# A change to a kernel

A Trainium2 kernel in raw Bass. Each change is traced through the code before it is run; then its result is given, and at the end why.

## The inputs

From the reference program:

~~~python
D_MODEL = 1024
BATCH = 1
SEQ = 512
DEPTH = 1
DEC_BATCH = 8
DEC_SEQ = 1
PAST_LEN = 4096
PAGE_SIZE = 128
HEAD_DIM = 64
NSA_HEADS = 8
NSA_KV_HEADS = 2
NSA_GROUP = NSA_HEADS // NSA_KV_HEADS
NSA_WIDTH = NSA_HEADS * HEAD_DIM
CMP_BLOCK = 32
CMP_STRIDE = 16
CMP_UNITS = CMP_BLOCK // CMP_STRIDE
SEL_BLOCK = 64
N_SELECT = 16
WINDOW = 512
DIFF_HEADS = 8
DIFF_QK_DIM = 32
DIFF_V_DIM = 2 * DIFF_QK_DIM
DIFF_WIDTH = DIFF_HEADS * DIFF_V_DIM
MIX_WIDTH = NSA_WIDTH + DIFF_WIDTH
KV_COLS = 2 * NSA_KV_HEADS * HEAD_DIM
DIFF_QK_COLS = DIFF_HEADS * 2 * DIFF_QK_DIM
PROJ_COLS = NSA_WIDTH + 3 * KV_COLS + 3 * NSA_HEADS + NSA_WIDTH + 2 * DIFF_QK_COLS + 2 * DIFF_WIDTH
ROPE_THETA = 500000.0
ROT_FRACTION = 4
Q_BLOCK = 128
NSA_Q_BLOCK = 64
NORM_EPS = 1e-6
NEG_INF = -1e30
FORCE_SCORE = 1e9
kernel_name = 'hymba_nsa_diffattn_decode_step'
~~~

The reference program's inputs, by name, type and shape:

~~~text
x_prompt: float32 [1, 512, 1024]
x_sample: float32 [8, 1, 1024]
cache_nsa_cmp_kv: float32 [1, 320, 128, 2, 2, 64]
cache_nsa_sel_kv: float32 [1, 320, 128, 2, 2, 64]
cache_diff_k: float32 [1, 320, 128, 8, 2, 32]
cache_diff_v: float32 [1, 320, 128, 8, 64]
state_nsa_win_kv: float32 [1, 8, 512, 2, 2, 64]
page_table: int32 [8, 32]
norm_w: float32 [1, 1024]
w_in: float32 [1, 1024, 3864]
nsa_q_norm: float32 [1, 64]
nsa_kc_norm: float32 [1, 64]
nsa_ks_norm: float32 [1, 64]
nsa_kw_norm: float32 [1, 64]
cmp_pos_k: float32 [1, 32, 64]
cmp_w1_k: float32 [1, 32, 64, 64]
cmp_w2_k: float32 [1, 64, 64]
cmp_pos_v: float32 [1, 32, 64]
cmp_w1_v: float32 [1, 32, 64, 64]
cmp_w2_v: float32 [1, 64, 64]
diff_q_norm: float32 [1, 32]
diff_k_norm: float32 [1, 32]
lambda_q1: float32 [1, 32]
lambda_k1: float32 [1, 32]
lambda_q2: float32 [1, 32]
lambda_k2: float32 [1, 32]
diff_out_norm: float32 [1, 64]
w_out: float32 [1, 1024, 1024]
~~~

## The kernel

This version passes the check below. Parts that the changes do not touch are left out, as marked.

~~~python
import numpy as np
import concourse.bass as bass
from concourse import mybir
from contextlib import ExitStack
F32 = mybir.dt.float32
I32 = mybir.dt.int32
ALU = mybir.AluOpType
ACT = mybir.ActivationFunctionType
AX = mybir.AxisListType
P = 128
D_MODEL, SEQ, DEC = 1024, 512, 8
PAST, PAGE, N_POOL = 4096, 128, 320
# ... lines 13 to 16 left out
TILES = SEQ // P
CHUNK, NCHUNK = 512, 8
COLS = CHUNK * NCHUNK
LP = 8
# ... lines 21 to 31 left out
C_QD, C_KD, C_QN = 0, 512, 1024
# ... lines 33 to 79 left out
    add = np.where(cand < N_CAND, 2 * ((cand + 1) % 2) + (bg % 2)[:, None], 0)
# ... lines 81 to 85 left out
    at, cols = 0, []
# ... lines 87 to 100 left out
    cut = np.cumsum([512, 256, 256, 256, 24, 512, 512, 512, 512, 512])[:-1]
# ... lines 102 to 149 left out
def program(nc, src, dst):
    ctx = ExitStack()
    with ctx:
# ... lines 153 to 179 left out
        proj = sb("proj", [P, TILES, COLS])
# ... lines 181 to 183 left out
        xn = sb("xn", [P, 4096])
        small8 = sb("small8", [P, 2048])
        banks = ctx.enter_context(nc.psum_tensor("banks", [P, 8, 512], F32))
        xt_flat = xt[:, :, :].rearrange("p k n -> p (k n)")
        def const(name):
            at, n = CONST_COLS[name]
            return consts[:, at:at + n]
        d_weights, own_rows, own_weights = work[:, 0:64], work[:, 64:72], work[:, 72:80]
        lam_work = work[:, 80:144]
        ident = const("ident")
        rope = const("rope").rearrange("p (t n) -> p t n", t=TILES + 1)
        ropec = const("ropec").rearrange("p (t n) -> p t n", t=2)
# ... lines 196 to 200 left out
        cmp_home = {0: proj[:, :, C_KVC:COLS], 1: ring[:, 0:8192].rearrange("p (t n) -> p t n", t=TILES)}
# ... lines 202 to 208 left out
        kc_n = xn[:, 0:2048].rearrange("p (b n) -> p b n", b=DEC)
        vc_n = xn[:, 2048:4096].rearrange("p (b n) -> p b n", b=DEC)
        kc_tmp = proj[:, :, C_VD:COLS]
        scores = wide[:, 0:PAST + 1]
        def kc_t(b):
            at = C_ZD + 256 * (b % 2)
            return proj[:, b // 2, at:at + 256]
        p_cmp = xn[0:64, 0:256]
        p_cmp_t = xn[:, 256:384].rearrange("p (n m) -> p n m", n=2)
        group_p = xn[:, 384:640].rearrange("p (n g m) -> p n g m", n=2, g=8)
        group_one = xn[:, 640:672].rearrange("p (n m) -> p n m", n=2)
        imp, mine = xn[:, 672:796], xn[:, 796:804]
        rank, rank2, slot_row = xn[:, 804:812], xn[:, 812:820], xn[:, 820:836]
        own = xn[:, 1024:1088].rearrange("p (j g) -> p j g", g=8)
        pairs = xn[:, 1088:1088 + 8 * N_CAND].rearrange("p (j i) -> p j i", i=N_CAND)
        chosen = xn[:, 1600:1600 + 8 * N_TOP].rearrange("p (s j) -> p s j", j=8)
        cmp_rows, win_rows = xn[:, 1720:1976], xn[:, 0:256]
        pos_w1 = xn[:, 0:2048].rearrange("p (k h l e) -> p k h l e", k=2, h=2, l=LP)
        pos_sum = xn[:, 2048:2176].rearrange("p (k e) -> p k e", k=2)
# ... lines 228 to 235 left out
        gates, new_gates = proj[:, :, C_G:C_G + 24], sample[:, C_G:C_G + 24]
        out_stats = stats[0:DEC, TILES, 0:DH]
        p_rows = proj[:, :, C_KVC:C_G].rearrange("p t (u n) -> p t u n", u=8)
        w1_again = proj[:, :, C_VD:COLS]
        win_kt = xn[:, :].rearrange("p (b n) -> p b n", b=DEC)
        win_v = xn[:, :].rearrange("p (b k n) -> p b k n", b=DEC, k=4)
# ... lines 242 to 244 left out
        p_turned_n = xn[:, :].rearrange("p (c k n) -> p c k n", c=4, k=TILES)
        c_exp = proj[:, :, C_KVC:C_KVC + 256].rearrange("p t (g n) -> p g t n", g=2)
# ... lines 247 to 251 left out
        def p_vc_block(r):
            return proj[:, r, C_PAD + 8:C_PAD + 8 + P]
        def z_t(k):
            return proj[:, :, C_ZN + P * k:C_ZN + P * k + P]
# ... lines 256 to 260 left out
        head_cols = const("blk64")[:, 48:80]
# ... lines 262 to 270 left out
        def s(name):
            if name not in S:
                S[name] = sem(name)
            return S[name]
# ... lines 275 to 280 left out
                self.eng.wait_ge(self.sem, self.n)
        def bc(ap, n, at):
            return ap.unsqueeze(at).broadcast_to(list(ap.shape[:at]) + [n] + list(ap.shape[at:]))
        CHUNKS = NCHUNK
# ... lines 285 to 295 stand in the diff
        def turn_number(name):
            return TURNS.index(name)
        def turn_home(name):
            at = {"qd": C_QD, "kd": C_KD, "qn": C_QN, "kv": C_KVC, "ks": C_KS, "kw": C_KW}
            col = C_ZN + P * int(name[1:]) if name[0] == "z" else at[name[:2]] + (P * int(name[2:]) if len(name) > 2 else 0)
            return proj[:, :, col:col + P]
# ... lines 302 to 319 left out
        V_ROUNDS = [j for j in range(DUOS) for _ in range(int(j not in V_NONE) + int(j in V_MORE))]
        def v_steps(j):
            return [V_EARLY + n for n, at in enumerate(V_ROUNDS) if at == j]
# ... lines 323 to 334 left out
        def step(name):
            return next(at.index(name) + 1 for at in STEPS.values() if name in at)
        def sel_step(n, name):
            return n * next(len(at) for at in STEPS.values() if name in at) + step(name)
        def page_dmas(eng, kind, cache, at, to, done):
# ... lines 340 to 342 left out
            for g, pg in enumerate(numbers):
                rows = cache[bass.ds(pg, 1), :, :].rearrange("o p n -> (o p) n")
                eng.dma_start(to(g), rows).then_inc(done, 16)
# ... lines 346 to 352 left out
        def sel_ranked(eng, kind, q, first, last, done="sel_in"):
# ... lines 354 to 359 left out
        def sel_fixed(eng, kind, b, done="sel_in"):
            halves = src["sel_cache"][:, :, :].rearrange("(a h g) k n -> a h k g n", h=2, g=2)
            for t in range(2):
                _, (at,) = nc.values_load_multi_w_load_instructions(
                    pages[0:1, bass.ds(b * PAGES + (PAGES - 1) * t, 1)], engines=[kind], min_val=0, max_val=N_POOL - 1,
                    skip_runtime_bounds_check_because="the DMA checks its own address")
                eng.dma_start(sel_kv[64 * t:64 * t + 64, 2 * (b % 4):2 * (b % 4) + 2, 0, :],
# ... lines 367 to 373 stand in the diff
            def load_w(c):
                sp.dma_start(w_ring[:, c % 2, :, 0:width(c)], src["w_in"][c, :, :].rearrange("p (k n) -> p k n", k=KC)[:, :, 0:width(c)]
                             ).then_inc(s(w_turn(c)[0]), 16)
            def load_k(n):
# ... lines 378 to 440 left out
            for v in range(64):
# ... lines 442 to 451 left out
                if v == SEL_MORE:
                    sp.wait_ge(s("sel_tensor"), sel_step(0, "sel_valued"))
                if SEL_MORE <= v < SEL_MORE + N_TOP:
                    n = SEL_FIRST + v - SEL_MORE
                    sel_ranked(sp, mybir.EngineType.SP, 13, n, n + 1)
                if v in (W_OUT_AT, W_OUT_AT + 2):
                    c = (v - W_OUT_AT) // 2
# ... lines 459 to 467 left out
            for n, t in enumerate((2, 3, 0, 1)):
# ... lines 469 to 473 left out
                sp.dma_start(dst["y_p"][t * P:(t + 1) * P, :], proj[:, t, at:at + 1024]).then_inc(s("stored"), 16)
# ... lines 475 to 481 left out
        def _(pe):
            mm, tr = nc.tensor.matmul, nc.tensor.transpose
            for k in range(KC):
                pe.wait_ge(s("x_scaled"), k + 1)
                pe.wait_ge(s(f"first_in{k}"), 32)
                for t in range(TILES):
                    last = mm(banks[:, FIRST_BANKS[t], :], xt[:, k, P * t:P * t + P], w_ring[:, 0, k, :],
# ... lines 489 to 491 left out
            def new_projection(c):
# ... lines 493 to 496 left out
                for m in range(2):
                    for j in range(4):
                        last = mm(banks[32 * j:32 * j + DEC, 5, 0:width(c)], xt[:, j + 4 * m, SEQ:SEQ + DEC],
                                  w_ring[:, c % 2, j + 4 * m, 0:width(c)], start=m == 0, stop=m == 1, tile_position=(0, 32 * j))
                last.then_inc(s("new_proj_ready"), 1)
            def first_layer(b):
# ... lines 503 to 508 left out
                rows = cmp_home[int(b == 1)].rearrange("p t (g k h l n) -> p k h l t g n", g=8, k=2, h=2, l=LP)
                for kv in range(2):
                    for lp in range(LP):
                        for half in range(2):
                            for g in range(2):
                                to = banks[64 * g:64 * g + 64, kv, 1 - half:1 - half + UNITS].rearrange("p (t b n) -> p t b n", t=TILES, b=8)
                                last = mm(to, w1[:, kv, half, lp, :], rows[:, kv, g, lp, :, :, :], start=lp + half == 0,
                                          stop=lp == LP - 1 and half == 1, tile_position=(0, 64 * g), skip_group_check=True)
# ... lines 517 to 535 left out
            def k_step(n):
# ... lines 537 to 543 left out
                for j in range(4):
                    last = mm(banks[32 * j:32 * j + 32, 6 + i % 2, :], q_blk[:, j, b, :],
                              k_ring[:, n % 4, :, P * j:P * j + P], start=b == 0, stop=b == DEC - 1,
                              tile_position=(0, 32 * j))
# ... lines 548 to 550 left out
                    own = bass.AP(tensor=consts, offset=CONST_COLS["ident"][0] + 4 * g,
                                  ap=[[consts.shape[1], P], [40, 4], [1, GRP]])
# ... lines 553 to 555 left out
            def turn_blocks(name):
# ... lines 557 to 566 left out
                last.then_inc(s("turned"), 1)
# ... lines 568 to 613 left out
            for i in range(16):
# ... lines 615 to 630 left out
                if i == 1:
                    pe.wait_ge(s("normed"), 1)
# ... lines 633 to 642 left out
                if i == 4:
                    pe.wait_ge(s("turned_kept"), turn_number("kc3") + 1)
# ... lines 645 to 657 left out
                if i == 5:
                    pe.wait_ge(s("cmp_vector"), step("cmp_probs"))
                    for nt in range(2):
                        last = tr(banks[:, 2, 256 + 64 * nt:256 + 64 * nt + 64], p_cmp[:, P * nt:P * nt + P], ident[0:64, 0:64])
                    last.then_inc(s("cmp_tensor"), 1)
                    pe.wait_ge(s("normed"), 2)
                    turn_blocks("kd0")
                    turn_blocks("kd1")
                if i == 6:
                    pe.wait_ge(s("cmp_vector"), step("group_probs"))
                    for nt in range(2):
                        mm(banks[:, 2, 0:2 * N_CAND], group_p[:, nt, :, :].rearrange("p g m -> p (g m)"),
                           const("overlap")[:, 124 * nt:124 * nt + 124], start=nt == 0, stop=nt == 1)
                    for half in range(2):
                        for nt in range(2):
                            for m in range(4):
                                last = mm(banks[32 * m:32 * m + 32, 2, P + P * half:2 * P + P * half], p_cmp_t[:, nt, 32 * half:32 * half + 32],
                                          vc_n[:, 4 * half + m, P * nt:P * nt + P], start=nt == 0, stop=nt == 1, tile_position=(0, 32 * m))
# ... lines 676 to 679 left out
                if i == 7:
# ... lines 681 to 684 left out
                    mm(banks[0:1, 2, 0:2 * P], ones[:, 0:1], spread[:, :], start=True, stop=True).then_inc(s("index_spread"), 1)
                    turn_blocks("kd2")
                    turn_blocks("kd3")
                if i == 8:
                    pe.wait_ge(s("turned_kept"), turn_number("kv1") + 1)
                    pe.wait_ge(s("w1_again_in"), 16)
                    pe.wait_ge(s("new_proj_used"), 7)
                    for kv in range(2):
                        for lp in range(LP):
                            for half in range(2):
                                for g in range(2):
                                    at = 256 + 64 * kv + 1 - half
                                    last = mm(banks[64 * g:64 * g + 64, 5, at:at + P_UNITS].rearrange("p (t u) -> p t u", t=TILES),
                                              w1_again[:, 2 * kv + half, HD * lp:HD * lp + HD], p_rows[:, :, :, 16 * kv + 8 * g + lp],
                                              start=lp + half == 0, stop=lp == LP - 1 and half == 1, tile_position=(0, 64 * g),
                                              skip_group_check=True)
                    last.then_inc(s("p_compressed"), 1)
                    pe.wait_ge(s("normed"), 3)
                    turn_blocks("qn0")
                    turn_blocks("qn1")
                if i == 9:
                    pe.wait_ge(s("p_hid"), 1)
                    mm(banks[0:32, 5, 0:P], p_hid[:, 0, :], w2[:, 0, :], start=True, stop=True, tile_position=(0, 0))
                    for r in range(GRP):
                        last = mm(banks[32 * r:32 * r + 32, 5, P:2 * P], p_hid[:, 1, :], w2[:, 1, :], start=True, stop=True,
                                  tile_position=(0, 32 * r))
# ... lines 711 to 713 left out
                if i == 10:
                    pe.wait_ge(s("p_kc_normed"), 1)
                    tr(banks[:, 5, 448:480], p_kc, ident[0:32, 0:32]).then_inc(s("p_kc_turned"), 1)
                if i == 11:
                    pe.wait_ge(s("win_vector"), step("win_key_placed"))
                    pe.wait_ge(s("index_ready"), 1)
                    for m in range(4):
                        for half in range(2):
                            b = 4 * half + m
                            last = mm(banks[32 * half:32 * half + 32, 2, :], q_nsa[:, b, 32 * half:32 * half + 32], win_kt[:, b, :],
                                      start=m == 0, stop=m == 3, tile_position=(0, 32 * half))
                    last.then_inc(s("win_tensor"), 1)
                    pe.wait_ge(s("normed"), 4)
                    turn_blocks("ks")
                    turn_blocks("kw")
                if i == 12:
                    pe.wait_ge(s("scores_kept"), 8)
                    for t in range(TILES):
                        for r in range(GRP):
                            for g in range(2):
                                last = mm(banks[:, 6 + g, 32 * (4 * t + r):32 * (4 * t + r) + 32],
                                          proj[64 * g:64 * g + 64, t, C_QN + P * r:C_QN + P * r + P], p_kc_t[64 * g:64 * g + 64, :],
                                          start=True, stop=True, tile_position=(64 * g, 0))
# ... lines 737 to 741 left out
                if i == 14:
                    pe.wait_ge(s("win_vector"), step("win_probs"))
                    for kt in range(4):
                        last = tr(banks[:, 2, 64 * kt:64 * kt + 64], p_win[:, P * kt:P * kt + P], ident[0:64, 0:64])
                    last.then_inc(s("win_tensor"), 1)
                    pe.wait_ge(s("c_probs"), 1)
                    for g in range(2):
                        for t in range(TILES):
                            last = tr(banks[:, 6 + g, P * t:P * t + P], c_exp[:, g, t, :], ident)
# ... lines 751 to 756 left out
                    for g in range(PAGES):
                        if g % 8 == 0 and g >= 16:
                            pe.wait_ge(s("probs_kept"), g // 8 - 1)
                        last = mm(banks[:, 6 + (g // 8) % 2, 64 * (g % 8):64 * (g % 8) + 64], scores[:, P * g:P * g + P], d_weights,
# ... lines 761 to 763 left out
                if i == 15:
                    pe.wait_ge(s("new_proj_used"), 8)
                    mm(banks[0:DEC, 5, 0:DH], own_rows, own_weights, start=True, stop=True).then_inc(s("own_weighted"), 1)
                    turn_blocks("z6")
                    turn_blocks("z7")
            def v_step(v):
# ... lines 770 to 773 left out
                for i in range(4):
                    last = mm(banks[32 * i:32 * i + 32, 7, :], probs_t[:, 4 * st + i, 32 * (b // 4):32 * (b // 4) + 32],
                              k_ring[:, st % 4, i, :], start=st == 0, stop=st == 7, tile_position=(0, 32 * i))
                last.then_inc(s("v_used"), 1)
            pe.wait_ge(s("probs_kept"), 4)
            for v in range(V_EARLY):
# ... lines 780 to 782 left out
            for half in range(2):
                for kt in range(4):
                    for m in range(4):
                        last = mm(banks[32 * m:32 * m + 32, 6, P * half:P * half + P], p_win_t[:, kt, 32 * half:32 * half + 32],
                                  win_v[:, 4 * half + m, kt, :], start=kt == 0, stop=kt == 3, tile_position=(0, 32 * m))
            last.then_inc(s("win_tensor"), 1)
            def scores_of(j):
# ... lines 790 to 794 left out
                    pe.wait_ge(s("turned_kept"), N_TURNS)
                for c in range(2):
                    if kind < 2:
                        at, q, k, rows = 64 * kind + 32 * c, C_QD + P * r, C_KD + P * r, 32
# ... lines 799 to 805 stand in the diff
                pe.wait_ge(s("scaled"), j + 1)
                if kind >= 2:
                    pe.wait_ge(s("scaled_first"), nsa_rounds(j))
                if kind != 1 and copies_before(j, 0):
# ... lines 810 to 812 left out
                for c in range(2):
                    if kind < 2 and c == 1:
                        break
                    for k in range(t + 1):
                        last = tr(banks[:, 4 + (kind if kind < 2 else c), P * k:P * k + P], e_slot(j, c)[:, P * k:P * k + P], ident)
                last.then_inc(s("turned_p"), 1)
            def values(m):
# ... lines 820 to 828 left out
                for k in range(keys):
                    c0 = P if k == keys - 1 else 0
                    for h in range(2):
                        mm(banks[64 * h:64 * h + 64, 6, c0:256], proj[:, k, C_VD + P * r + 64 * h:C_VD + P * r + 64 * h + 64],
                                  p_turned_d(h)[:, k, c0:256], start=k == 0, stop=k == keys - 1, tile_position=(0, 64 * h),
                           skip_group_check=True)
                for br, at in ((0, C_VS), (1, C_VW)):
                    for k in range(keys):
                        c0 = P if k == keys - 1 else 0
                        for g in range(2):
                            mm(banks[64 * g:64 * g + 64, 6, 256 + c0:512], proj[:, k, at + 64 * g:at + 64 * g + 64],
                               p_turned_n[:, 2 * br + g, k, c0:256], start=br + k == 0, stop=False, tile_position=(0, 64 * g),
                               skip_group_check=True)
                for g in range(2):
                    last = mm(banks[64 * g:64 * g + 64, 6, 256:512].rearrange("p (t n) -> p t n", t=2), p_vc_block(r)[:, 64 * g:64 * g + 64],
                              proj[:, 2 * tp:2 * tp + 2, C_KVC + P * g:C_KVC + P * g + P], start=False, stop=True,
                              tile_position=(0, 64 * g), skip_group_check=True)
                last.then_inc(s("pv_n"), 1)
            def pick():
                pe.wait_ge(s("v_added"), DEC)
                for half in range(2):
                    for m in range(4):
                        own = const("diag").rearrange("p (b m h) -> p m b h", b=4, m=4)[:, m, :, :]
                        at = 32 * half + 8 * m
                        last = mm(banks[:, 7, at:at + 8].rearrange("p (b h) -> p b h", b=4), v_own(half)[:, P * m:P * m + P], own,
                                  start=True, stop=True)
                last.then_inc(s("v_picked"), 1)
            def out_sums(half):
# ... lines 857 to 860 left out
                for r in range(GRP):
                    last = mm(banks[32 * r:32 * r + 32, 6 - half, 0:256], head_cols, squares(r), start=True, stop=True,
                              tile_position=(0, 32 * r))
                last.then_inc(s("out_summed"), 1)
            def out_spread(half, pair):
# ... lines 866 to 869 left out
                for r in (2 * pair, 2 * pair + 1):
                    if half + r > 0:
                        pe.wait_ge(s("out_spread"), GRP * half + r)
                    mm(spread_at(half, r), head_rows[32 * r:32 * r + 32, :], out_scale[32 * r:32 * r + 32, :],
                       start=True, stop=True, tile_position=(32 * r, 0)).then_inc(s("out_spread"), 1)
            def out_block(t, k):
                at = C_QN + P * k if k < 4 else C_QD + P * (k - 4)
                return proj[:, t, at:at + P]
            def y_step(n):
# ... lines 879 to 888 left out
                last = mm(banks[:, 6, :], out_block(t, k), w_out[:, k, 512 * c:512 * c + 512], start=k == 0, stop=k == KC - 1)
                if k == KC - 1:
                    last.then_inc(s("y_out"), 1)
            def turn_new_out():
                pe.wait_ge(s("o_diff_kept"), 1)
                for r in range(GRP):
                    for br in range(4):
                        of = o_parts[:, br, :, r] if br < 3 else o_diff[:, r, :]
                        last = mm(banks[32 * br:32 * br + DEC, 7, P * r:P * r + P], of, ident, start=True, stop=True,
                                  tile_position=(0, 32 * br))
                last.then_inc(s("new_out_turned"), 1)
            def sel_scores(n):
                pe.wait_ge(s("sel_vector"), sel_step(n, "sel_placed"))
                pe.wait_ge(s("pv_d_kept"), SEL_AT[n] // 8)
                pe.wait_ge(s("pv_n_kept"), SEL_AT[n] // 8)
                for q in (0, 4, 1, 5, 2, 6, 3, 7):
                    last = mm(banks[32 * (q // 4):32 * (q // 4) + 32, 6, :], q_sel[:, 8 * n + q, :], sel_kv[:, q, :, 0:64],
                              start=q % 4 == 0, stop=q % 4 == 3, tile_position=(0, 32 * (q // 4)))
                last.then_inc(s("sel_tensor"), 1)
            def sel_turn_max(n):
                pe.wait_ge(s("sel_vector"), sel_step(n, "sel_row_max"))
                mm(banks[64:65, 6, 0:64], small[0:64, 0:1], ident[0:64, 0:64], start=True, stop=True,
                   tile_position=(0, 64)).then_inc(s("sel_tensor"), 1)
            def sel_turn_back(n):
                pe.wait_ge(s("sel_vector"), sel_step(n, "sel_max_paired"))
                mm(banks[64:128, 6, 64:65], sel_line[0:1, 0:64], ones[0:1, 0:1], start=True, stop=True,
                   tile_position=(0, 64)).then_inc(s("sel_tensor"), 1)
            def sel_sums(n):
                pe.wait_ge(s("sel_exps"), n + 1)
                mm(banks[64:128, 6, 72:73], const("pair")[0:64, 0:64], small[0:64, 2:3], start=True, stop=True,
                   tile_position=(0, 64)).then_inc(s("sel_tensor"), 1)
            def sel_turn_probs(n):
                pe.wait_ge(s("sel_vector"), sel_step(n, "sel_probs"))
                for m in range(SP_SLOTS):
                    last = tr(banks[0:64, 6, 64 * m:64 * m + 64], p_sel[:, 64 * m:64 * m + 64], ident[0:64, 0:64])
                last.then_inc(s("sel_tensor"), 1)
            def sel_values(n):
                pe.wait_ge(s("sel_vector"), sel_step(n, "sel_probs_kept"))
                pe.wait_ge(s("sel_new_in"), 64 * (n + 1))
                for qh in range(2):
                    for m in range(SP_SLOTS):
                        for i in range(4):
                            last = mm(banks[32 * i:32 * i + 32, 6, 128 + 64 * qh:192 + 64 * qh], p_sel_t[:, m, :],
                                      sel_kv[:, 4 * qh + i, m, 64:128], start=m == 0, stop=m == SP_SLOTS - 1, tile_position=(0, 32 * i))
                last.then_inc(s("sel_tensor"), 1)
            def sel_turn_out(n):
                pe.wait_ge(s("sel_vector"), sel_step(n, "sel_values_kept"))
                for qh in range(2):
                    for g in range(2):
                        own = bass.AP(tensor=consts, offset=CONST_COLS["ident"][0] + 36 * g + 16 * qh,
                                      ap=[[consts.shape[1], P], [72, 2], [1, GRP]])
                        last = mm(banks[64 * g:64 * g + 64, 6, 256 + 8 * qh:264 + 8 * qh], sel_rows[qh], own,
                                  start=True, stop=True, tile_position=(0, 64 * g))
                last.then_inc(s("sel_tensor"), 1)
            for j in range(DUOS + 5):
                for n in range(2):
                    if j == SEL_AT[n] + 5:
# ... lines 946 to 948 left out
                if j == NORM_AT:
                    out_sums(0)
                if j in (NORM_AT + 2, NORM_AT + 4):
                    out_spread(0, (j - NORM_AT) // 2 - 1)
# ... lines 953 to 959 stand in the diff
                    last.then_inc(s("win_tensor"), 1)
                if j >= 11 and j % 8 == 3:
                    m = j // 8 - 1
                    if m == 5:
# ... lines 964 to 966 left out
                    if m in (SEL_AT[0] // 8, SEL_AT[1] // 8):
                        pe.wait_ge(s("sel_vector"), sel_step(0 if m == SEL_AT[0] // 8 else 1, "sel_out_kept"))
# ... lines 969 to 980 left out
                for n in range(2):
                    if j == SEL_AT[n]:
                        sel_scores(n)
                    if j == SEL_AT[n] + 1:
                        sel_turn_max(n)
                    if j == SEL_AT[n] + 2:
                        sel_turn_back(n)
                    if j == SEL_AT[n] + 3:
                        sel_sums(n)
                    if j == SEL_AT[n] + 4:
                        sel_turn_probs(n)
                    if j == SEL_AT[n] + 5:
                        sel_turn_out(n)
            def y_part(t, k):
                for c in range(2):
                    last = mm(banks[:, 2 * t + c, :], out_block(t, k), w_out[:, k, 512 * c:512 * c + 512], start=k == 0, stop=k == KC - 1)
# ... lines 997 to 1013 left out
            for k in range(KC):
                last = tr(banks[:, 7, DEC * k:DEC * k + DEC], sample[:, P * k:P * k + P], ident[0:DEC, 0:DEC])
# ... lines 1016 to 1019 left out
            for c in range(2):
                for m in range(2):
                    for i in range(4):
                        last = mm(banks[32 * i:32 * i + DEC, 6 + c, :], new_o_t[:, i + 4 * m, :], w_out[:, i + 4 * m, 512 * c:512 * c + 512],
                                  start=m == 0, stop=m == 1, tile_position=(0, 32 * i))
# ... lines 1025 to 1029 left out
        def _(act):
# ... lines 1031 to 1038 left out
            def keep_tile(n):
                c, t = n // TILES, n % TILES
                act.wait_ge(s("proj_ready"), n + 1)
                if n == 12:
                    act.wait_ge(s("normed"), 2)
                of = banks[:, FIRST_BANKS[t] if c == 0 else 3 + n % 2, 0:width(c)]
# ... lines 1045 to 1051 stand in the diff
                last.then_inc(s("proj_kept"), 1)
            def sigmoids(b):
                act.wait_ge(s("pre_ready"), b + 1)
                if b > 0:
# ... lines 1056 to 1063 left out
            def keep_turn(name):
                n = turn_number(name)
                of = banks[:, n % 2, :]
                act.wait_ge(s("turned"), n + 1)
                if name[:2] == "kc":
                    h = int(name[2:])
                    A(proj[:, h, C_ZD:C_ZD + 512], of, ACT.Copy).then_inc(s("turned_kept"), 1)
                elif name[:2] == "kv":
                    act.wait_ge(s("turned"), turn_number("kv1") + 1)
# ... lines 1073 to 1085 left out
            def roots(c):
                at, n = ((0, 16), (16, 16), (32, 8), (40, 4))[c]
                act.wait_ge(s("head_means"), c + 1)
# ... lines 1089 to 1118 left out
            for i in range(16):
# ... lines 1120 to 1177 left out
                if i == 14:
                    act.wait_ge(s("c_turned"), 1)
                    for g in range(2):
                        A(proj[:, :, C_KVC + P * g:C_KVC + P * g + P], banks[:, 6 + g, :].rearrange("p (t n) -> p t n", t=TILES),
# ... lines 1182 to 1230 left out
            def keep_y(p):
                t, c = 2 + p % 2, p // 2
                act.wait_ge(s("y_out"), p + 1)
                A(proj[:, t, C_ZN + 512 * c:C_ZN + 512 * c + 512], banks[:, 6, :], ACT.Copy).then_inc(s("y_kept"), 1)
            for j in range(DUOS + 5):
# ... lines 1236 to 1252 left out
                if j == SEL_AT[0] + 6:
                    act.wait_ge(s("sel_tensor"), sel_step(0, "sel_valued"))
                if SEL_AT[0] + 6 <= j < SEL_AT[0] + 19:
                    for n in range(2 * (j - SEL_AT[0] - 6), 2 * (j - SEL_AT[0] - 5)):
                        sel_ranked(act, mybir.EngineType.Activation, 14 + n // N_TOP, SEL_FIRST + n % N_TOP, SEL_FIRST + n % N_TOP + 1)
                for n in range(2):
                    if j == SEL_AT[n] + 2:
# ... lines 1260 to 1267 left out
        def _(dve):
# ... lines 1269 to 1271 left out
            def rotate(x, table, half, heads, rows, t1, t2):
                cc = bc(table[0:rows, 0:2 * half], heads, 1)
                s1 = bc(table[0:rows, 2 * half:3 * half], heads, 1)
                s2 = bc(table[0:rows, 3 * half:4 * half], heads, 1)
# ... lines 1276 to 1291 left out
            def norm_heads(of, st, c, tmp, rows, table):
                at, n, d, _, weights = HEADS[c]
                x = heads_of(of, c)
                L(V.tensor_tensor(x, x, st[:, at:at + n].unsqueeze(2).broadcast_to([rows, n, d]), ALU.mult))
                for h, m, w in weights:
                    y = x[:, h:h + m, :]
                    last = V.tensor_tensor(y, y, bc(params[0:rows, w:w + d], m, 1), ALU.mult)
                L(last)
                table, half = (table[:, 32:48], 4) if d == DQ else (table[:, 0:32], 8)
                return rotate(x, table, half, n, rows, tmp[:, 0:2 * half * n].rearrange("p (h n) -> p h n", h=n),
# ... lines 1302 to 1307 left out
            def means_of(c, tmp):
                for t in range(TILES):
                    dve.wait_ge(s("proj_kept"), 4 * c + t + 1)
                    last = mean_squares(proj[:, t, :], stats[:, t, :], c, tmp)
                last.then_inc(s("head_means"), 1)
            def norm_of(c, tmp):
                dve.wait_ge(s("head_roots"), c + 1)
                invert(stats[:, 0:TILES, :], c)
                for t in range(TILES):
                    last = norm_heads(proj[:, t, :], stats[:, t, :], c, tmp, P, rope[:, t, :])
                    if t < TILES - 1:
                        L(last)
                last.then_inc(s("normed"), 1)
# ... lines 1321 to 1378 left out
                hidden(pre, sig[:, :, 0:NCMP], hid, NCMP).then_inc(s("hid_ready"), 1)
            def keep_scores(i):
                dve.wait_ge(s("k_used"), 8 * i + 8)
                if i == 4:
# ... lines 1383 to 1388 stand in the diff
                rows = slice(32 * cc, 32 * cc + 32)
                to = bass.AP(tensor=small8, offset=32 * cc * 2048 + cc, ap=[[2048, 32], [256, 4], [36, 8]])
                last = V.tensor_copy(to, banks[rows, 5, 0:32].rearrange("p (n b) -> p n b", b=DEC))
            last.then_inc(s("q_placed"), 1)
# ... lines 1393 to 1398 left out
            norm_of(0, early_tmp)
# ... lines 1400 to 1403 left out
            norm_of(1, early_tmp)
# ... lines 1405 to 1424 left out
            turned = banks[:, 5, 0:80].rearrange("p (n b) -> p n b", b=DEC)
            for g in range(2):
                to = bass.AP(tensor=q_nsa, offset=64 * g * 512 + 4 * g, ap=[[512, 64], [72, 8], [1, 4]])
                V.tensor_copy(to, turned[64 * g:64 * g + 64, 0:4, :].rearrange("p r b -> p b r"))
                for par in range(2):
                    for b0 in range(2):
                        to = bass.AP(tensor=q_sel, offset=64 * par * 512 + 80 * b0 + 40 * g + 4 * par, ap=[[512, 64], [128, 4], [1, 4]])
                        V.tensor_copy(to, turned[64 * g:64 * g + 64, 0:4, :].rearrange("p r (b c) -> p c b r", c=2)[:, b0, :, :])
            V.tensor_copy(k_new[:, :, :], turned[:, 4:10, :]).then_inc(s("q_placed"), 1)
# ... lines 1434 to 1445 left out
            L(V.tensor_tensor(kc_heads, kc_heads, bc(params[:, 256:320], 32, 1), ALU.mult))
# ... lines 1447 to 1453 left out
                    if nt + g < 2:
                        L(last)
            last.then_inc(s("kc_normed"), 1)
            means_of(2, late_tmp)
# ... lines 1458 to 1466 stand in the diff
                dve.wait_ge(s("proj_kept"), n + 1)
                L(V.tensor_scalar(e, e, 1.0, None, ALU.add))
                L(V.reciprocal(e, e))
                V.tensor_tensor(z, z, e, ALU.mult).then_inc(s("z_done"), 1)
# ... lines 1471 to 1482 left out
            L(V.scalar_tensor_tensor(block_row, block_row, 4.0, const("blockadd"), ALU.mult, ALU.add))
            dve.wait_ge(s("cmp_tensor"), step("cmp_probs_turned"))
            L(V.tensor_copy(p_cmp_t, banks[:, 2, 256:384].rearrange("p (n m) -> p n m", n=2)))
# ... lines 1486 to 1491 stand in the diff
            V.tensor_copy(cmp_rows, banks[:, 2, 128:384])
            L(V.tensor_tensor(own, imp[:, 0:64].rearrange("p (g j) -> p j g", g=8), bc(const("mine"), 8, 1), ALU.mult))
            L(V.tensor_reduce(mine, own, AX.X, ALU.add))
            others = bc(imp[:, N_CAND:2 * N_CAND], 8, 1)
# ... lines 1496 to 1504 left out
            L(V.tensor_tensor(chosen, bc(rank, N_TOP, 1), const("slots").unsqueeze(2).broadcast_to([P, N_TOP, 8]), ALU.is_equal))
            L(V.tensor_tensor(chosen, chosen, bc(block_row[:, 0:8], N_TOP, 1), ALU.mult))
# ... lines 1507 to 1509 left out
            for par in range(2):
                one = slot_row.rearrange("p (m t) -> p t m", t=2)[:, par, :]
                last = V.tensor_tensor(spread[:, P * par:P * par + P].rearrange("p (q m) -> p q m", m=SP_SLOTS),
                                       bc(one, 16, 1), const("eye16").unsqueeze(2).broadcast_to([P, 16, SP_SLOTS]), ALU.mult)
# ... lines 1514 to 1548 left out
            L(V.tensor_tensor(kc2, kc2, bc(params[0:32, 256:320], 2, 1), ALU.mult))
# ... lines 1550 to 1560 left out
            for g in range(2):
                last = V.tensor_tensor(by_tile[:, g, :, :, :], by_tile[:, g, :, :, :],
                                       bc(const("cmpneg").rearrange("p (t n) -> p t n", t=TILES), GRP, 2), ALU.add)
# ... lines 1564 to 1578 left out
            for g in range(2):
                last = V.tensor_tensor(c_tile[:, g, :, :, :], c_tile[:, g, :, :, :],
                                       bc(const("cmp01").rearrange("p (t n) -> p t n", t=TILES), GRP, 2), ALU.mult)
# ... lines 1582 to 1601 left out
            L(V.tensor_tensor(small[:, 58:59], const("e12")[:, 1:2], work[:, 158:159], ALU.mult))
            L(V.tensor_tensor(small[:, 58:59], small[:, 58:59], const("e12")[:, 0:1], ALU.add))
# ... lines 1604 to 1606 left out
            V.tensor_scalar(own_rows, const("bmap"), scores[:, PAST:PAST + 1], None, ALU.mult)
            V.tensor_scalar(own_weights, const("hmap"), small[:, 58:59], None, ALU.mult)
            V.tensor_scalar(d_weights, const("dmap"), small[:, 58:59], None, ALU.mult).then_inc(s("diff_weights"), 1)
# ... lines 1610 to 1619 left out
            dve.wait_ge(s("win_tensor"), step("win_valued"))
            V.tensor_copy(win_rows, banks[:, 6, 0:256]).then_inc(s("win_vector"), 1)
            def mask_max(j):
                r, tp, t, kind, n = duo(j)
# ... lines 1624 to 1630 stand in the diff
                dve.wait_ge(s("exps"), j + 1)
                sums = row_sum[:, j % 4, :]
                e0, e1 = e_slot(j, 0)[:, 0:n], e_slot(j, 1)[:, 0:n]
                L(V.reciprocal(sums, sums))
# ... lines 1635 to 1649 left out
            def keep_n(m):
                r, tp = of_set(m)
                dve.wait_ge(s("pv_d_kept"), m + 1)
                V.tensor_tensor(proj[:, 2 * tp:2 * tp + 2, C_QN + P * r:C_QN + P * r + P],
# ... lines 1654 to 1673 left out
            def gate(half, r):
                tp = 1 - half
                dve.wait_ge(s("out_spread"), GRP * half + (GRP if half else 2 * (r // 2) + 2))
                o = proj[:, 2 * tp:2 * tp + 2, C_QD + P * r:C_QD + P * r + P]
# ... lines 1678 to 1690 left out
            def sel_max(n):
                dve.wait_ge(s("sel_tensor"), sel_step(n, "sel_scored"))
                new = banks[0:64, 6, 448:512]
                L(V.tensor_tensor(new, new, const("selmask")[0:64, :], ALU.add))
# ... lines 1695 to 1726 left out
            L(V.tensor_reduce(own_b, const("diag").rearrange("p (b h) -> p b h", b=4), AX.X, ALU.max))
            for j in range(DUOS + 5):
                for n in range(2):
                    if j == SEL_AT[n] + 5:
                        sel_keep_values(n)
                for b in range(DEC):
                    if j == V_ROUNDS[8 * b + 7 - V_EARLY] + 1:
# ... lines 1734 to 1740 stand in the diff
                    keep_v()
                if 1 <= j < DUOS + 1:
                    scale(j - 1)
                if 3 <= j < DUOS + 3 and j % 4 != 3:
# ... lines 1745 to 1752 left out
                for n in range(2):
                    if j == SEL_AT[n] - 1:
                        sel_place(n)
                    if j == SEL_AT[n]:
                        sel_max(n)
                    if j == SEL_AT[n] + 1:
                        sel_pair(n)
                    if j == SEL_AT[n] + 2:
                        sel_negate(n)
                    if j == SEL_AT[n] + 3:
                        sel_scale(n)
                    if j == SEL_AT[n] + 4:
                        sel_keep_probs(n)
                    if j == SEL_AT[n] + 5:
# ... lines 1767 to 1771 left out
            for t in (2, 3):
                y = proj[:, t, C_ZN:C_ZN + 1024]
# ... lines 1774 to 1799 left out
            L(V.tensor_tensor(d_new, d_new, bc(params[0:DEC, 320:384], DH, 1), ALU.mult))
# ... lines 1801 to 1803 left out
            def add_x(t, turn):
                dve.wait_ge(s("y_summed"), turn)
                V.tensor_tensor(proj[:, t, 1024:2048].rearrange("p (c n) -> p c n", c=2), banks[:, 2 * t:2 * t + 2, :],
# ... lines 1807 to 1818 left out
        def _(pool):
# ... lines 1820 to 1822 left out
            pool.wait_ge(s("normed"), 2)
            pool.dma_start(dst["p_dk"][:, :].rearrange("(t p) n -> p t n", p=P), proj[:, :, C_KD:C_KD + 512]).then_inc(s("p_dk_stored"), 16)
# ... lines 1825 to 1832 left out
            pool.wait_ge(s("normed"), 4)
            for name, k_cols, v_cols in (("p_sel", C_KS, C_VS), ("p_win", C_KW, C_VW)):
                for c, at in ((0, k_cols), (P, v_cols)):
                    pool.dma_start(dst[name][:, c:c + P].rearrange("(t p) n -> p t n", p=P), proj[:, :, at:at + P]).then_inc(s("p_ks_stored"), 16)
            pool.wait_ge(s("proj_kept"), 20)
            pool.dma_start(dst["p_cmp"][:, :].rearrange("(t p) n -> p t n", p=P), proj[:, :, C_KVC:C_KVC + 256]).then_inc(s("p_cmp_stored"), 16)
# ... lines 1839 to 1850 left out
            pool.dma_start(dst["p_dv"][:, :].rearrange("(t p) n -> p t n", p=P), proj[:, :, C_VD:C_VD + 512]).then_inc(s("p_dv_stored"), 16)
# ... lines 1852 to 1892 left out
~~~

## The check

Each version is built for the chip and then run in the instruction-level simulator with its race detector on. The run must end, and the outputs must be finite and agree with the reference within bounds. A version can fail by a data race, a semaphore race, a deadlock, NaN or inf, wrong values, a read of memory that it has not written, or a refusal by the build. The simulator fills memory that was never written with NaN and refuses most reads of bytes that still belong to an earlier tile.

## Change 1, to the kernel above

~~~diff
--- before.py
+++ after.py
@@ -285,11 +285,11 @@
         FIRST_BANKS = (3, 4, 6, 7)
         K_STEPS, K_TURN, K_LAST = 64, 6, 4
         K_LATE = (2, 2, 2, 2, 3, 3, 3, 2, 3, 3, 3, 2)
-        V_EARLY = 4
+        V_EARLY = 2
         DUOS, SETS = 64, 8
         SEL_AT = (13, 37)
         PICK_AT, NORM_AT, Y_AT = 65, 45, (53, 56, 61, 64)
-        V_NONE, V_MORE = (0, 1, 33, 36, 39, 41, 44, 46, 49, 50), (19, 23, 54, 57, 59, 62)
+        V_NONE, V_MORE = (2, 32, 37, 40, 44, 58), (14, 16, 54, 61)
         TURNS = ["qd0", "qd1", "qd2", "qd3", "kc0", "kc1", "kc2", "kc3", "kd0", "kd1", "kv0", "kv1", "kd2", "kd3",
                  "qn0", "qn1", "qn2", "qn3", "ks", "kw", "z0", "z1", "z2", "z3", "z4", "z5", "z6", "z7"]
         N_TURNS = len(TURNS)
@@ -367,7 +367,7 @@
                               halves[bass.ds(at, 1), t, :, :, :].rearrange("o k g n -> (o k) g n")).then_inc(s(done), 16)
         SEL_FIRST, SEL_LAST = 2, 2 + N_TOP
         SEL_DMAS, SEL_EARLY, SEL_SHARED = 4 * 2 + 8 * N_TOP, 2 * 2 + 5 * N_TOP, 3 * N_TOP
-        SEL_MORE, W_OUT_AT = 25, V_EARLY + next(v for v in range(64) if v >= V_EARLY and V_ROUNDS[v - V_EARLY] > SEL_AT[1] + 4)
+        SEL_MORE, W_OUT_AT = 26, V_EARLY + next(v for v in range(64) if v >= V_EARLY and V_ROUNDS[v - V_EARLY] > SEL_AT[1] + 4)
         block = ctx.enter_context(nc.Block())
         @block.sync
         def _(sp):
@@ -799,7 +799,11 @@
                     else:
                         at, q, k, rows = 64 * c, C_QN + P * r, (C_KS, C_KW)[kind - 2], 64
                     last = mm(banks[:, 2 * (j % 2) + c, 0:n].rearrange("p (k n) -> p k n", n=P), proj[at:at + rows, t, q:q + P],
-                              proj[at:at + rows, 0:t + 1, k:k + P], start=True, stop=True, tile_position=(at, 0))
+                              proj[at:at + rows, 0:t + 1, k:k + P], start=True, stop=t < 2, tile_position=(at, 0), skip_group_check=True)
+                if t >= 2:
+                    for c in range(2):
+                        last = mm(banks[:, 2 * (j % 2) + c, P * t:P * t + P], ident, const("causal"), start=False, stop=True,
+                                  skip_group_check=True)
                 last.then_inc(s("scored"), 1)
             def turn(j):
                 r, tp, t, kind, n = duo(j)
@@ -953,7 +957,7 @@
                 if j not in Y_AT:
                     for n in y_steps(j):
                         y_step(n)
-                if j == 1:
+                if j == 3:
                     pe.wait_ge(s("win_vector"), step("win_rows_kept"))
                     for half in range(2):
                         last = turn_own(win_rows, banks[:, 6, 256:288], half)
@@ -1045,7 +1049,7 @@
                 last = A(proj[:, t, c * CHUNK:c * CHUNK + width(c)], of, ACT.Copy, scale=x_rs[:, t:t + 1])
                 if 20 <= n < 28:
                     if n == 20:
-                        act.wait_ge(s("normed"), 4)
+                        act.wait_ge(s("head_means"), 4)
                     if n >= 22:
                         act.wait_ge(s("z_done"), n - 21)
                     last = A(z_tmp[:, n % 2, :], of, ACT.Exp, scale=neg_rs[:, t:t + 1])
@@ -1383,6 +1387,7 @@
                     dve.wait_ge(s("pre_ready"), DEC)
                 V.tensor_copy(wide[:, CHUNK * i:CHUNK * i + CHUNK], banks[:, 6 + i % 2, :]).then_inc(s("scores_kept"), 1)
             early_tmp, late_tmp = proj[:, 0, C_KS:C_KS + CHUNK], small8[:, 1024:1536]
+            norm_tmp = xn[:, 1088:1600]
             a_hidden(0)
             dve.wait_ge(s("new_turned"), 1)
             for cc in range(4):
@@ -1458,9 +1463,8 @@
             means_of(3, late_tmp)
             keep_scores(4)
             sum_new(5)
-            norm_of(2, late_tmp)
-            norm_of(3, late_tmp)
-            dve.wait_ge(s("normed"), 4)
+            dve.wait_ge(s("turned"), turn_number("kc3") + 1)
+            norm_of(2, norm_tmp)
             def silu_z(n):
                 c, t = n // TILES, n % TILES
                 e, z = z_tmp[:, n % 2, :], proj[:, t, c * CHUNK:(c + 1) * CHUNK]
@@ -1486,6 +1490,8 @@
             L(V.tensor_reduce(group_one.rearrange("p n m -> p (n m)"), p_cmp_t.rearrange("p n (m r) -> p (n m) r", r=GRP),
                               AX.X, ALU.add))
             V.tensor_copy(group_p, bc(group_one, 8, 2)).then_inc(s("cmp_vector"), 1)
+            norm_of(3, norm_tmp)
+            dve.wait_ge(s("normed"), 4)
             silu_z(21)
             dve.wait_ge(s("cmp_tensor"), step("importance"))
             L(V.tensor_copy(imp, banks[:, 2, 0:2 * N_CAND]))
@@ -1624,7 +1630,8 @@
                 dve.wait_ge(s("scored"), j + 1)
                 both = banks[:, 2 * (j % 2):2 * (j % 2) + 2, :]
                 diag = both[:, :, P * t:P * t + P]
-                L(V.tensor_tensor(diag, diag, bc(const("causal"), 2, 1), ALU.add))
+                if t < 2:
+                    L(V.tensor_tensor(diag, diag, bc(const("causal"), 2, 1), ALU.add))
                 V.tensor_reduce(row_max[:, j % 4, :], both[:, :, 0:n], AX.X, ALU.max, negate=True).then_inc(s("maxed"), 1)
             def scale(j):
                 r, tp, t, kind, n = duo(j)
@@ -1734,7 +1741,7 @@
                         add_v(b)
                 if j < DUOS:
                     mask_max(j)
-                if j == 1:
+                if j == 3:
                     dve.wait_ge(s("win_tensor"), step("win_out"))
                     V.tensor_copy(o_parts[:, 2, :, :], banks[:, 6, 256:288].rearrange("p (b r) -> p b r", r=GRP)).then_inc(s("win_vector"), 1)
                 if j == PICK_AT + 1:
~~~

### Trace

1. Hunks in order.
   - V_EARLY 4→2, with new V_NONE and V_MORE. This remaps V steps (bank 7, k_ring, v_used, v_added) to rounds.
   - SEL_MORE 25→26; W_OUT_AT moves through V_EARLY.
   - scores_of: for t >= 2 a second matmul adds `const("causal")` into banks 0 to 3.
   - PE win_out turn: round 1→3 (bank 6, 256:288).
   - ACT keep_tile(20): waits head_means 4 instead of normed 4.
   - norm_tmp = xn[:, 1088:1600] is added.
   - norm_of(2) uses norm_tmp after a wait on turned.
   - norm_of(3) moves behind group_probs.
   - mask_max adds the mask only for t < 2.
   - DVE keep of win_out: round 1→3.

2. V count. V_ROUNDS has 64 − 6 + 4 = 62 entries and 62 + V_EARLY 2 = 64 steps. Before it was 64 − 10 + 6 = 60, plus 4. The totals agree. The last entry is round 63, so add_v(7) falls in DVE round 64, before PICK_AT 65.

3. Hand run of the map. Rounds 0, 1, 3, 4, ..., 13 give 13 entries, indices 0 to 12. Round 14 is in V_MORE, so it takes indices 13 and 14. By `V_EARLY + n` these are V steps 15 and 16. Round 15 has step 17, and round 16 has steps 18 and 19. Later doubles: round 54 has steps 53 and 54; round 61 has steps 60 and 61.

4. Question: what does the pair 15, 16 mean? The matmul writes `banks[32 * i:32 * i + 32, 7, :]` with `start=st == 0, stop=st == 7`, eight steps per batch. Step 15 closes batch 1 and step 16 opens batch 2 in the same whole bank. The DVE takes a batch out in `if j == V_ROUNDS[8 * b + 7 - V_EARLY] + 1: add_v(b)`. For b = 1 that is V_ROUNDS[13] + 1 = 15. So step 16, issued in PE round 14, may overwrite bank 7 only after DVE round 15 begins. The first lines of v_step are left out. Either they wait on v_added, or the overwrite is unordered with the add.

5. Did the earlier map have such a pair? With V_EARLY 4 the doubles were round 19 (21, 22), 23 (26, 27), 54 (50, 51), 57 (54, 55), 59 (57, 58) and 62 (61, 62). None straddles 8b+7 and 8b+8. The new 53, 54 and 60, 61 do not either, and neither do 18, 19. Round 14 is the only straddle.

6. Suppose v_step(16) waits for v_added. Can the DVE reach round 15? SEL_AT[0] is 13, so DVE round 14 contains `if j == SEL_AT[n] + 1: sel_pair(n)`. The pairing works on the turned row maxima, produced by PE `sel_turn_max` into `banks[64:65, 6, 0:64]`, also at `j == SEL_AT[n] + 1`, round 14. That PE block is the last in the loop body: after `sel_turn_out(n)` comes `def y_part`. Every V step of round 14 is therefore issued before sel_turn_max(0).

7. The cycle: PE stands in round 14 at step 16, waiting for add_v(1). The DVE stands in round 14 at sel_pair(0), waiting for sel_turn_max(0), which is behind step 16 on PE. add_v(1) is in DVE round 15, behind sel_pair(0). Neither moves. The bodies of add_v and sel_pair are left out, but the data flow forces both edges: sel_turn_back consumes "sel_max_paired", and `pick` counts v_added to DEC.

8. Causal matmul. Bits in columns 0:n are set by the start=True matmul; the second has start=False on P*t:P*t+P inside n, so it accumulates. ident.T @ causal equals causal, with queries on partitions, as in the old add. "scored" rides on the last matmul, and MATMULs complete in program order per the Trainium skill's TensorE page. The DVE add is dropped for exactly t >= 2. No double mask.

9. win_out at round 3. win_rows is xn[:, 0:256], under p_turned_n[:, 0, 0, :], first filled by a kind 2 duo (j = 2). Its copy needs turned_p from a turn that waits scaled 3, which the DVE gives in round 3 after its own win_out keep. That turn follows the win_out matmuls, so the rows are read first. Bank 6 is next used by values in round 11.

10. norm_tmp. Columns 1088:1600 lie in kc_n (0:2048). The new `dve.wait_ge(s("turned"), turn_number("kc3") + 1)` is 8, so the kc turns have read it. p_cmp, p_cmp_t, group_p and imp end at 804 or below; own ends at 1088. `pairs` shares the columns but follows norm_of(3) on the same engine, after the normed 4 wait.

11. keep_tile(20). Only means_of still uses late_tmp, and head_means 4 follows its last use. The old line waited on normed 4, which needs roots(3), so roots(3) is ahead of tile 20 on ACT. silu_z(21) after norm_of(3) closes no new loop. The home of z_tmp is left out.

12. W_OUT_AT. Rounds up to 41 hold 42 − 4 + 2 = 40 entries, so the inner value is 42 and W_OUT_AT is 44 (before: 42 + 4 = 46). If only the ring wait protects w_out, it now reaches step 40 in round 39, ahead of sel_values(1) in round 42. Lines 459 to 467 are left out, so this stays open and is not counted.

13. SEL_MORE 26: the explicit sel_valued(0) wait is met in round 18, which needs steps up to 21; these are loaded before v = 26. No stall.

14. Weighing. The straddle in round 14 is fixed by the constants and occurs on every schedule: with a v_added wait PE and DVE lock; without one, bank 7 would be a race. A kernel that reuses one bank for eight batches needs the wait, so the forecast is a deadlock in round 14. The w_out position is a lesser, later risk.

Verdict before the run: it deadlocks (chance of passing: 12 in 100).

### Result

The version deadlocked.

~~~text
DeadlockException: Deadlock detected!
simulate(): machine quiescent with 43 timeline(s) still parked — deadlock:
  core 0 I-10126: parked on SemWait { wait: SyncWait { sync_type: semaphore, id: 237, ant_name: Some("maxed"), wait_mode: sem_ge_imm, wait_value: Some(16), wait_reg: None }, receive_overhead_ns: 4 }
  core 0 I-11686: parked on SemWait { wait: SyncWait { sync_type: semaphore, id: 129, ant_name: Some("sel_tensor"), wait_mode: sem_ge_imm, wait_value: Some(2), wait_reg: None }, receive_overhead_ns: 7 }
  core 0 I-12792: parked on SemWait { wait: SyncWait { sync_type: semaphore, id: 129, ant_name: Some("sel_tensor"), wait_mode: sem_ge_imm, wait_value: Some(6), wait_reg: None }, receive_overhead_ns: 8 }
  core 0 I-4319: parked on SemWait { wait: SyncWait { sync_type: semaphore, id: 128, ant_name: Some("v_used"), wait_mode: sem_ge_imm, wait_value: Some(17), wait_reg: None }, receive_overhead_ns: 0 }
  core 0 I-7803: parked on SemWait { wait: SyncWait { sync_type: semaphore, id: 189, ant_name: Some("v_added"), wait_mode: sem_ge_imm, wait_value: Some(2), wait_reg: None }, receive_overhead_ns: 29 }
[cut]
~~~

## Trying a fix

Steps 4 to 7 hold: `v_added` 2 is PE's V step 16, `sel_tensor` 2 DVE's `sel_pair(0)`; the message is cut. Doubling round 15 instead opens batch 2 after `add_v(1)`. Step 12's `V_EARLY +` likely stood for the four `k_ring` slots; 4 restores that distance.

~~~diff
--- before.py
+++ after.py
@@ -290,5 +290,5 @@
         SEL_AT = (13, 37)
         PICK_AT, NORM_AT, Y_AT = 65, 45, (53, 56, 61, 64)
-        V_NONE, V_MORE = (2, 32, 37, 40, 44, 58), (14, 16, 54, 61)
+        V_NONE, V_MORE = (2, 32, 37, 40, 44, 58), (15, 16, 54, 61)
         TURNS = ["qd0", "qd1", "qd2", "qd3", "kc0", "kc1", "kc2", "kc3", "kd0", "kd1", "kv0", "kv1", "kd2", "kd3",
                  "qn0", "qn1", "qn2", "qn3", "ks", "kw", "z0", "z1", "z2", "z3", "z4", "z5", "z6", "z7"]
@@ -368,5 +368,5 @@
         SEL_FIRST, SEL_LAST = 2, 2 + N_TOP
         SEL_DMAS, SEL_EARLY, SEL_SHARED = 4 * 2 + 8 * N_TOP, 2 * 2 + 5 * N_TOP, 3 * N_TOP
-        SEL_MORE, W_OUT_AT = 26, V_EARLY + next(v for v in range(64) if v >= V_EARLY and V_ROUNDS[v - V_EARLY] > SEL_AT[1] + 4)
+        SEL_MORE, W_OUT_AT = 26, 4 + next(v for v in range(64) if v >= V_EARLY and V_ROUNDS[v - V_EARLY] > SEL_AT[1] + 4)
         block = ctx.enter_context(nc.Block())
         @block.sync
~~~

Step 15 alone stands in round 14; steps 16 and 17 stand in round 15, where `add_v(1)` precedes the DVE's other work. The total stays 64, later steps keep their rounds, and no pair straddles a batch. `W_OUT_AT` becomes 46, whose ring slot is freed by step 42 in round 42, behind `sel_values(1)`. The remaining risk is a fault after round 14 in lines left out, such as the changed causal sums or ring waits; passing is more likely than not. Chance of passing: 82 in 100.

The patched version passed the check.

The run confirms that moving the double round from 14 to 15 cures the deadlock; it was not run on a chip. The `W_OUT_AT` edit was tested only together with that. Its reading, "likely stood for the four `k_ring` slots", and the forecast's ring wait for `w_out` guess at left-out lines. That edit is not proven necessary: it puts the value back to 46, gives up the change's earlier position and may add unneeded order.

## Why change 1 failed

Rule, from the code: bank 7 holds one batch's eight V steps at a time, so a batch's opening step has to wait for `add_v` of the batch before, and nothing that `add_v`, or the DVE's work ahead of it, waits for may be issued after that step on PE. Before the change the positions of the double rounds protected this, since none straddled a batch.

A chip would hang too: the Trainium skill's page on debugging hangs lists unsatisfiable semaphore waits as a cause. Not run there.

The trace in hindsight. Step 3's map decided it, with steps 5 to 7, which hold. Steps 4, 6 and 7 leaned on the left-out heads of `v_step`, `add_v` and `sel_pair`; the failing run fits both edges.

Step 9 assumed that duo 2 has kind 2, and step 11 left the home of `z_tmp` open; both rest on left-out lines. The doubt in step 12 stays unsettled: the failing run stopped before it could matter, and the patched version has `W_OUT_AT` at 46, so neither run tests 44.

To carry over. When a change remaps steps to rounds on an in-order engine, list every round with two steps and check whether it closes one batch of a shared accumulator bank and opens the next. Then see whether the engine that empties the bank needs, before it can do so, something issued after the opening step.
